# A change to a kernel

A Trainium2 kernel in raw Bass. Each change is traced through the code before it is run; then its result is given, and at the end why.

## The inputs

From the reference program:

~~~python
D_MODEL = 1024
BATCH = 1
SEQ = 256
DEPTH = 2
N_MIXERS = 2
N_ATTN_LAYERS = (DEPTH + 1) // 2
N_GDN_LAYERS = DEPTH // 2
D_FF = 2816
NORM_EPS = 1e-6
ATTN_Q_HEADS = 16
ATTN_KV_HEADS = 4
ATTN_HEAD_DIM = 64
ATTN_GROUP = ATTN_Q_HEADS // ATTN_KV_HEADS
WINDOW = 128
ATTN_BLOCK = 128
ROPE_DIM = ATTN_HEAD_DIM // 4
ROPE_THETA = 500000.0
ATTN_Q_W = ATTN_Q_HEADS * ATTN_HEAD_DIM
ATTN_KV_W = ATTN_KV_HEADS * ATTN_HEAD_DIM
ATTN_IN = ATTN_Q_W + 2 * ATTN_KV_W
GDN_HEADS = 8
GDN_DK = 128
GDN_DV = 128
GDN_CONV = 4
GDN_CHUNK = 64
GDN_QK_W = GDN_HEADS * GDN_DK
GDN_V_W = GDN_HEADS * GDN_DV
GDN_CONV_W = 2 * GDN_QK_W + GDN_V_W
GDN_IN = GDN_CONV_W + GDN_V_W + 2 * GDN_HEADS
kernel_name = "hybrid_swa_sink_gdn_macaron"
_drawn_inputs = setup_inputs
def setup_inputs(seed: int = 0) -> dict:
    key = jax.random.key(seed)
    ks = jax.random.split(key, 24)
    f32 = jnp.float32
    def nrm(k, shape, fan_in):
        return jax.random.normal(k, shape, f32) * (fan_in ** -0.5)
    def gain(k, shape):
        return 1.0 + 0.05 * jax.random.normal(k, shape, f32)
    x = jax.random.normal(ks[0], (BATCH, SEQ, D_MODEL), f32)
    positions = (jnp.arange(SEQ, dtype=jnp.int32)[None, :]
                 + jax.random.randint(ks[1], (BATCH, 1), 0, 4096, dtype=jnp.int32))
    dt = jnp.exp(jax.random.uniform(ks[17], (N_GDN_LAYERS, GDN_HEADS), f32, np.log(1e-3), np.log(1e-1)))
    return {
        "x": x,
        "positions": positions,
        "ffn1_norm": gain(ks[2], (DEPTH, D_MODEL)),
        "ffn1_w_gate_up": nrm(ks[3], (DEPTH, D_MODEL, 2 * D_FF), D_MODEL),
        "ffn1_w_down": nrm(ks[4], (DEPTH, D_FF, D_MODEL), D_FF),
        "mix_norm": gain(ks[5], (DEPTH, D_MODEL)),
        "ffn2_norm": gain(ks[6], (DEPTH, D_MODEL)),
        "ffn2_w_gate_up": nrm(ks[7], (DEPTH, D_MODEL, 2 * D_FF), D_MODEL),
        "ffn2_w_down": nrm(ks[8], (DEPTH, D_FF, D_MODEL), D_FF),
        "attn_w_in": nrm(ks[9], (N_ATTN_LAYERS, D_MODEL, ATTN_IN), D_MODEL),
        "attn_b_in": 0.02 * jax.random.normal(ks[10], (N_ATTN_LAYERS, ATTN_IN), f32),
        "attn_sinks": jax.random.normal(ks[11], (N_ATTN_LAYERS, ATTN_Q_HEADS), f32),
        "attn_w_out": nrm(ks[12], (N_ATTN_LAYERS, ATTN_Q_W, D_MODEL), ATTN_Q_W),
        "attn_b_out": 0.02 * jax.random.normal(ks[13], (N_ATTN_LAYERS, D_MODEL), f32),
        "gdn_w_in": nrm(ks[14], (N_GDN_LAYERS, D_MODEL, GDN_IN), D_MODEL),
        "gdn_conv_w": nrm(ks[15], (N_GDN_LAYERS, GDN_CONV, GDN_CONV_W), GDN_CONV),
        "gdn_A_log": jnp.log(jax.random.uniform(ks[16], (N_GDN_LAYERS, GDN_HEADS), f32, 1.0, 16.0)),
        "gdn_dt_bias": dt + jnp.log(-jnp.expm1(-dt)),
        "gdn_norm_w": gain(ks[18], (N_GDN_LAYERS, GDN_DV)),
        "gdn_w_out": nrm(ks[19], (N_GDN_LAYERS, GDN_V_W, D_MODEL), GDN_V_W),
        "final_norm": gain(ks[20], (D_MODEL,)),
    }
def setup_inputs(seed=0):
    import zlib
    import numpy as np
    out = dict(_drawn_inputs(seed))
    spreads = {}
    factors = {'gdn_norm_w': 2.681}
    for name, (base, spread) in spreads.items():
        noise = np.random.default_rng([zlib.crc32(name.encode()), seed]).standard_normal(out[name].shape)
        drawn = base * np.exp(spread * noise) if base else spread * noise
        out[name] = __import__('jax').numpy.asarray(drawn.astype(out[name].dtype))
    for name, factor in factors.items():
        out[name] = (out[name] * factor).astype(out[name].dtype)
    return out
~~~

## The kernel

This version passes the check below. Parts that the changes do not touch are left out, as marked.

~~~python
from contextlib import ExitStack
import numpy as np
import concourse.bass as bass
from concourse import mybir
ALU = mybir.AluOpType
ACT = mybir.ActivationFunctionType
F32 = mybir.dt.float32
F32R = mybir.dt.float32r
BF16 = mybir.dt.bfloat16
I32 = mybir.dt.int32
AX = mybir.AxisListType.X
P = 128
D = 1024
SEQ = 256
TT = SEQ // P
KT = D // P
DFF = 2816
FC = 256
NCH = DFF // FC
EPS = 1e-6
BANK = 512
UNIT = 2048
RING = 4
HQ, HKV, DH = 16, 4, 64
PAIRS = HQ // 2
ROT = 8
THETA = 500000.0
MASKED = -1e30
GH, DK = 8, 128
HG = 4
NG = GH // HG
CONV = 4
LEVELS = [2, 4, 8, 16, 32, 64]
GU_UNITS = 2 * NCH
DOWN_UNITS = DFF // (2 * P)
FFN_UNITS = GU_UNITS + DOWN_UNITS
ATT_IN_UNITS, OUT_UNITS = 6, D // (2 * P)
GDN_IN_UNITS = 4 * NG * 2
U_FFN = [0] * 4
U_FFN[0] = 0
U_ATT = U_FFN[0] + FFN_UNITS
U_ATT_OUT = U_ATT + ATT_IN_UNITS
U_FFN[1] = U_ATT_OUT + OUT_UNITS
U_FFN[2] = U_FFN[1] + FFN_UNITS
U_GDN = U_FFN[2] + FFN_UNITS
U_GDN_OUT = U_GDN + GDN_IN_UNITS
U_FFN[3] = U_GDN_OUT + OUT_UNITS
U_END = U_FFN[3] + FFN_UNITS
E_FFN, E_ATT, E_GDN = [0, 2, 3, 5], 1, 4
GDN_COLS = [part * D + g * HG * DK for g in range(NG) for part in range(4)]
ATT_COLS = [D, 0, BANK]
A_LOADS = G_LOADS = 4
GATE_G = 7
NORM_ROWS, CONV_ROWS = 2 * 3 * KT, CONV * 3 * D // P
def norm_col(e, kt):
    return (e % 3) * 2 * KT + (e // 3) * KT + kt
def quarters(e):
    if e in (0, E_GDN, 6):
        return [(t, half) for t in range(TT) for half in range(2)]
    return [(t, half) for half in range(2) for t in range(TT)]
RSTD_FFN, RSTD_ATT, RSTD_GDN, RSTD_FINAL = [1, 3, 4, 7], 2, 4, 7
RESIDUAL_UNIT = [U_ATT, U_FFN[1], U_FFN[2], U_GDN, U_FFN[3], U_END]
PHASE_UNIT = [U_FFN[0], U_ATT, U_FFN[1], U_FFN[2], U_GDN, U_FFN[3]]
POOL_UNITS = [U_GDN + 5 + 2 * n for n in range(4 * NG)]
def splits(u):
    by_pool = sum(v <= u for v in POOL_UNITS)
    return by_pool if u in POOL_UNITS else u + 1 - by_pool
ATT_BANKS = [(6, 7), (0, 1), (2, 3)]
HALF_PAIRS = PAIRS // 2
ITEMS = [(t, p) for c in range(2) for t in range(TT) for p in range(c * HALF_PAIRS, (c + 1) * HALF_PAIRS)]
FILLS = [f for i in range(0, len(ITEMS), 2)
         for f in ([(i, i + 1)] if ITEMS[i][0] == 0 else [(i,), (i + 1,)])]
ITEM_FILL = [n for n, items in enumerate(FILLS) for _ in items]
STEPS = len(ITEMS) + 3
PROBS = 4
Q_BIAS_STEP, Q_STEP = 5, 7
Q_FIRST, Q_PARTS = 10, [2, 1, 1, 1, 1]
OUT_FIRST, OUT_PARTS = 12, [1] * 6 + [2]
FIRST_FILLS = 6
Q_FILL = FIRST_FILLS + sum(items[-1] + 2 <= Q_STEP for items in FILLS)
FILL_NO = [FIRST_FILLS + n + (2 if items[-1] + 2 > Q_STEP else 0) for n, items in enumerate(FILLS)]
OUTS = [(c, t) for c in range(2) for t in range(TT)]
OUT_LAST = [max(i for i, (t1, p) in enumerate(ITEMS) if t1 == t and p // HALF_PAIRS == c) for c, t in OUTS]
OUT_PV = [ITEM_FILL[i] + 1 for i in OUT_LAST]
OUT_STEP = [i + 4 for i in OUT_LAST]
CONV_BANKS = [(0, 1), (2, 3), (6, 7)]
R_BANK, KK_BANK, QK_BANK = [2, 3], [6, 2], [7, 3]
Y_BANK, Z_BANK, ZT_BANK = [2, 3], [6, 0], [7, 1]
U_BANK, O_BANK, W_BANK, S_BANK, QS_BANK = [2, 6], [7, 3], 3, 6, 2
RHO, RK = 12, 13
FILL_Q, FILL_K, FILL_A, FILL_X, FILL_AQK, FILL_V, FILL_O, FILLS_G = range(0, 16, 2)
EVACS_G = 10
TWO_PI = 2 * np.pi
TURN = [6.28125, 0.001935302734375, TWO_PI - 6.28125 - 0.001935302734375]
ROUND = 12582912.0
PI_BELOW = 3.1415925
INV_FREQ = THETA ** (-np.arange(0, 2 * ROT, 2, dtype=np.float32) / (2 * ROT))
def build(nc, x, positions, ffn1_norm, ffn1_w_gate_up, ffn1_w_down, mix_norm, ffn2_norm,
# ... lines 99 to 101 left out
    with ctx:
        def sb(name, shape, dt=F32, where=ctx):
            return where.enter_context(nc.sbuf_tensor(name, shape, dt))
        def sem(name):
            return ctx.enter_context(nc.semaphore(name))
        sb("to_grid_0", [P, 96])
        x_sb = sb("x_sb", [P, TT, D])
        xT_hi = sb("xT_hi", [P, KT, SEQ], F32R)
        xT_lo = sb("xT_lo", [P, KT, SEQ], F32R)
        w_raw = [sb(f"w_raw{i}", [P, UNIT]) for i in range(RING)]
        w_hi = [sb(f"w_hi{i}", [P, UNIT], F32R) for i in range(RING)]
        w_lo = [sb(f"w_lo{i}", [P, UNIT], F32R) for i in range(RING)]
        y_sb = sb("y_sb", [P, TT, D])
        ident = sb("ident", [P, P])
        diag_rstd = sb("diag_rstd", [P, TT, P])
        norm_cols = sb("norm_cols", [P, NORM_ROWS])
# ... lines 118 to 160 left out
        with ExitStack() as gdn_mem:
# ... lines 162 to 183 left out
            with ExitStack() as late:
                gU = sb("gU", [P, TT, HG, P], F32, late)
                Lm = [sb(f"Lm{t}", [P, HG, P], F32, late) for t in range(TT)]
                AT = [sb(f"AT{t}", [P, HG, P], F32, late) for t in range(TT)]
                Y = [sb(f"Y{t}", [P, HG, P], F32, late) for t in range(TT)]
                X = [sb(f"X{t}", [P, HG, P], F32, late) for t in range(TT)]
                XT = [sb(f"XT{t}", [P, HG, P], F32, late) for t in range(TT)]
        bank = [ctx.enter_context(nc.psum_tensor(f"bank{i}", [P, BANK], F32)) for i in range(8)]
        ENTER_BANKS = [4, 2]
        ACC = [(6, 7), (0, 1)]
        GATE_UP = [(6, 7), (0, 1), (2, 3)]
        def gu_banks(j):
            return GATE_UP[0] if j == 0 else GATE_UP[1] if j % 2 else GATE_UP[2]
        raw_loaded = [sem(f"raw_loaded{i}") for i in range(RING)]
        first_hi = sem("first_hi")
        first_split = sem("first_split")
        hi_ready = sem("hi_ready")
        split_ready = sem("split_ready")
        pool_split = sem("pool_split")
        unit_done = sem("unit_done")
        x_loaded = [sem(f"x_loaded{t}") for t in range(TT)]
        rows_loaded = sem("rows_loaded")
        conv_loaded = sem("conv_loaded")
        ident_ready = sem("ident_ready")
        cols_psum = sem("cols_psum")
        cols_ready = sem("cols_ready")
# ... lines 210 to 212 left out
        xT_psum = sem("xT_psum")
        xT_hi_ready = sem("xT_hi_ready")
        xT_lo_ready = sem("xT_lo_ready")
# ... lines 216 to 302 left out
        def rounds(eng, f, body):
            if f == 0:
                body(0)
            with eng.Fori(1 if f == 0 else 0, (NCH - 1) // 2) as i:
                body(i)
        def wait_split(eng, u0, i=0):
            if u0 in POOL_UNITS:
                eng.wait_ge(pool_split, splits(u0))
            else:
                eng.wait_ge(split_ready, splits(u0) + 4 * i)
        def block_columns(ap, b, odd):
            return ap.rearrange("p (n h b) -> p n h b", h=2, b=b)[:, :, odd, :]
        def looped(i):
            return not isinstance(i, int)
        block = ctx.enter_context(nc.Block())
        def raw_wait(u0, i):
            return 32 * (u0 // RING + 1) + 32 * i
        @block.sync
        def _(sp):
            def load(u0, i, src):
                if u0 >= RING or looped(i):
                    wait_split(sp, u0 - RING, i)
                for half in range(2):
                    dst, s = src(half)
                    sp.dma_start(dst(w_raw[u0 % RING]), s).then_inc(raw_loaded[u0 % RING], 16)
            def gate_up(u0, i, w, kh, c):
                v = w.rearrange("(h t p) (g c n) -> h g c p t n", h=2, t=4, p=P, g=2, c=NCH)
                load(u0, i, lambda g: (
                    lambda raw: raw[:].rearrange("p (t g n) -> p t g n", t=4, g=2)[:, :, g, :], v[kh, g, c]))
                if u0 == 0:
                    load_x(1)
            def rows(u0, w, d):
                v = w.rearrange("(d t p) n -> d t p n", t=2, p=P)
                load(u0, 0, lambda t: (lambda raw: raw[:, t * D:(t + 1) * D], v[d, t]))
            def columns(u0, w, kh, col):
                v = w.rearrange("(h s t p) n -> h s p t n", h=2, s=2, t=2, p=P)
                load(u0, 0, lambda s: (
                    lambda raw: raw[:, s * D:(s + 1) * D].rearrange("p (t n) -> p t n", t=2),
                    v[kh, s][:, :, col:col + BANK]))
            def ffn(f, w_gu, w_down):
                u = U_FFN[f]
                for kh in range(2):
                    gate_up(u + kh, 0, w_gu, kh, 0)
                def two_chunks(i):
                    for c in range(2):
                        for kh in range(2):
                            gate_up(u + 2 + 2 * c + kh, i, w_gu, kh, 2 * i + 1 + c)
                rounds(sp, f, two_chunks)
                for d in range(DOWN_UNITS):
                    rows(u + GU_UNITS + d, w_down, d)
            def load_x(t):
                sp.dma_start(x_sb[:, t, :], x[0, t * P:(t + 1) * P, :]).then_inc(x_loaded[t], 16)
            load_x(0)
            for n, w in enumerate([ffn1_norm, mix_norm, ffn2_norm]):
                sp.dma_start(norm_rows[n * 2 * KT:(n + 1) * 2 * KT, :],
                             w.rearrange("l (t p) -> (l t) p", p=P)).then_inc(rows_loaded, 16)
            ffn(0, ffn1_w_gate_up[0], ffn1_w_down[0])
            for n, col in enumerate(ATT_COLS):
                for kh in range(2):
                    columns(U_ATT + 2 * n + kh, attn_w_in[0], kh, col)
            for d in range(OUT_UNITS):
                rows(U_ATT_OUT + d, attn_w_out[0], d)
            ffn(1, ffn2_w_gate_up[0], ffn2_w_down[0])
            ffn(2, ffn1_w_gate_up[1], ffn1_w_down[1])
            for n, col in enumerate(GDN_COLS):
                for kh in range(2):
                    columns(U_GDN + 2 * n + kh, gdn_w_in[0], kh, col)
            for d in range(OUT_UNITS):
                rows(U_GDN_OUT + d, gdn_w_out[0], d)
            ffn(3, ffn2_w_gate_up[1], ffn2_w_down[1])
            for t in range(TT):
                for half in range(2):
                    at = slice(half * BANK, (half + 1) * BANK)
                    sp.wait_ge(y_ready, 2 * t + half + 1)
                    sp.dma_start(out[0, t * P:(t + 1) * P, at], y_sb[:, t, at]).then_inc(out_stored, 16)
            sp.wait_ge(out_stored, 16 * 2 * TT)
        @block.gpsimd
        def _(pool):
            steps = [0]
            def after(ins):
                steps[0] += 1
                ins.then_inc(pool_step, 1)
                pool.wait_ge(pool_step, steps[0])
# ... lines 386 to 400 left out
            def rotate(v, t, heads):
                r1, r2 = v[:, :, 0:ROT], v[:, :, ROT:2 * ROT]
                sin, cos = sincos[:, 0, t, 0:heads, :], sincos[:, 1, t, 0:heads, :]
                m = [r[:, 0:heads, :] for r in rot]
                pool.tensor_tensor(m[0], r1, cos, ALU.mult)
                pool.tensor_tensor(m[1], r2, sin, ALU.mult)
                pool.tensor_tensor(m[2], r2, cos, ALU.mult)
                after(pool.tensor_tensor(m[3], r1, sin, ALU.mult))
                pool.tensor_tensor(r1, m[0], m[1], ALU.subtract)
                return pool.tensor_tensor(r2, m[2], m[3], ALU.add)
# ... lines 411 to 454 left out
            def split_lo(u):
                pool.wait_ge(hi_ready, u + 1)
                pool.tensor_tensor(w_lo[u % RING][:], w_raw[u % RING][:], w_hi[u % RING][:].bitcast(F32),
                                   ALU.subtract).then_inc(pool_split, 1)
            def decay_rows(g):
                for t in range(TT):
                    for h in range(HG):
                        z = pool.tensor_scalar(gU[:, t, h, :], upper[:], gates[:, 1, t, HG * g + h:HG * g + h + 1],
                                               None, ALU.mult)
                    z.then_inc(gU_ready, 1)
# ... lines 465 to 486 left out
        def _(act):
            def split_hi(u0, i=0):
                act.wait_ge(raw_loaded[u0 % RING], raw_wait(u0, i))
                if u0 >= RING:
                    act.wait_ge(unit_done, u0 - RING + 1 + 4 * i)
                act.activation(w_hi[u0 % RING][:], w_raw[u0 % RING][:], ACT.Copy).then_inc(hi_ready, 1)
            def square(e, t, src, junk):
                act.activation(junk, src, ACT.Square, accum_out=ssq[:, t:t + 1]).then_inc(ssq_ready, 1)
            def root(n, cols=slice(0, TT)):
                act.wait_ge(inv_ready, n)
                act.activation(rstd[:, cols], inv_ms[:, cols], ACT.Sqrt).then_inc(rstd_ready, 1)
            def enter_hi(e, ns=range(4)):
                for n in ns:
                    t, half = quarters(e)[n]
                    act.wait_ge(xT_psum, 4 * e + n + 1)
                    for j in range(4):
                        kt = 4 * half + j
                        z = act.activation(xT_hi[:, kt, t * P:(t + 1) * P],
                                           bank[ENTER_BANKS[t] + half][:, j * P:(j + 1) * P], ACT.Copy,
                                           scale=norm_cols[:, norm_col(e, kt):norm_col(e, kt) + 1])
                    z.then_inc(xT_hi_ready, 1)
            def hT_hi_part(f, j, i):
                act.wait_ge(hT_psum, NCH * f + j + 1 + 2 * i)
                act.activation(hT_hi[:, bass.ds((j + 2 * i) * BANK, BANK)], bank[4 + j % 2][:],
                               ACT.Copy).then_inc(hT_hi_ready, 1)
            def gate_chunk(f, j, i, before):
                u, c = U_FFN[f] + 2 * j, NCH * f + j
                act.wait_ge(unit_done, u + 2 + 4 * i)
                for t in range(TT):
                    if c >= 2 or looped(i):
                        act.wait_ge(h_ready, 2 * (c - 2) + t + 1 + 4 * i)
                    act.activation(silu_g[j % 2][:, t, :], bank[gu_banks(j)[t]][:, 0:FC], ACT.Silu,
                                   scale=rstd[:, t:t + 1]).then_inc(silu_ready, 1)
                split_hi(u + 4, i)
                if before:
                    hT_hi_part(f, j - 1, i)
                split_hi(u + 5, i)
            def ffn(f):
                e, u = E_FFN[f], U_FFN[f]
                if f == 0:
                    enter_hi(e, range(1, 2))
                    split_hi(1)
                    enter_hi(e, range(2, 4))
                    split_hi(2)
                else:
                    enter_hi(e)
                for t in range(TT):
                    square(e, t, x_sb[:, t, :], y_sb[:, t, :])
                split_hi(u + RING - 1)
                if f == 3:
                    act.wait_ge(unit_done, U_FFN[3])
                    act.dma_start(final_w[:], final_norm.rearrange("(o n) -> o n", o=1).broadcast_to([P, D])
                                  ).then_inc(final_loaded, 16)
                root(RSTD_FFN[f])
                act.wait_ge(rstd_ready, RSTD_FFN[f])
                gate_chunk(f, 0, 0, False)
                if f == 0:
                    act.wait_ge(cols_psum, 2)
                    act.activation(conv_cols[:], bank[5][:, 0:CONV_ROWS], ACT.Copy).then_inc(conv_cols_ready, 1)
                def two_chunks(i):
                    gate_chunk(f, 1, i, True)
                    gate_chunk(f, 2, i, True)
                rounds(act, f, two_chunks)
                for d in range(DOWN_UNITS - 1):
                    if u + GU_UNITS + d + RING < U_END:
                        split_hi(u + GU_UNITS + d + RING)
                    if d == 0:
                        hT_hi_part(f, NCH - 1, 0)
            act.dma_start(conv_rows,
                          gdn_conv_w[0].rearrange("j (t p) -> (j t) p", p=P)).then_inc(conv_loaded, 16)
            act.wait_ge(cols_psum, 1)
            act.activation(norm_cols[:], bank[0][:, 0:NORM_ROWS], ACT.Copy).then_inc(cols_ready, 1)
            act.wait_ge(cols_ready, 1)
            act.wait_ge(raw_loaded[0], raw_wait(0, 0))
            for j in range(4):
                at = slice(j * BANK, (j + 1) * BANK)
                act.activation(w_hi[0][:, at], w_raw[0][:, at], ACT.Copy).then_inc(first_hi if j < 3 else hi_ready, 1)
                if j == 0:
                    enter_hi(0, range(1))
            ffn(0)
            enter_hi(E_ATT)
            act.wait_ge(unit_done, U_ATT)
            act.dma_start(b_in[:], attn_b_in[0:1, :].broadcast_to([P, 3 * BANK])).then_inc(a_loaded, 16)
            act.dma_start(b_out[:], attn_b_out[0:1, :].broadcast_to([P, D])).then_inc(a_loaded, 16)
            act.dma_start(sink[:], attn_sinks[0:1, :].broadcast_to([P, HQ])).then_inc(a_loaded, 16)
# ... lines 572 to 578 left out
            act.activation(sincos[:].rearrange("p s t h r -> p (s t h r)"),
                           ang[:].rearrange("p s t a -> p (s t a)"), ACT.Sin).then_inc(rope_ready, 1)
            def att_evac(f, dst, src):
                act.wait_ge(a_fill, f + 1)
                act.activation(dst, src, ACT.Copy).then_inc(a_evac, 1)
            split_hi(U_ATT + 4)
            split_hi(U_ATT + 5)
# ... lines 586 to 590 left out
            def q_evac(c, f0):
                for t in range(TT):
                    att_evac(f0 + t, qT[:, 4 * c:4 * c + 4, t * P:(t + 1) * P],
                             bank[4 + (f0 + t) % 2][:].rearrange("p (k n) -> p k n", k=4))
# ... lines 595 to 660 left out
            def squares(g, f, row, signal):
                t = f % 2
                act.wait_ge(g_fill, FILLS_G * g + f + 1)
                for h in range(HG):
                    z = act.activation(Lm[t][:, h, :], bank[4 + f % 2][:, h * DK:(h + 1) * DK], ACT.Square,
                                       accum_out=sc[:, row, t, h:h + 1])
                z.then_inc(signal, 1)
            def g_copy(g, f, dst):
                act.wait_ge(g_fill, FILLS_G * g + f + 1)
                act.activation(dst, bank[4 + f % 2][:].rearrange("p (h n) -> p h n", h=HG),
                               ACT.Copy).then_inc(g_evac_act, 1)
            def copy(ready, value, dst, b, signal):
                act.wait_ge(ready, value)
                act.activation(dst, bank[b][:].rearrange("p (h n) -> p h n", h=HG), ACT.Copy).then_inc(signal, 1)
            for g in range(NG):
                def b_and_a():
                    act.wait_ge(ba_psum, 1)
                    act.activation(ba_T[:], bank[6][:, 0:SEQ], ACT.Copy).then_inc(ba_ready, 1)
                def k_squares():
                    for t in range(TT):
                        squares(g, FILL_K + t, 1, kq_ssq)
# ... lines 682 to 736 left out
                for t in range(TT):
                    act.wait_ge(g_fill, FILLS_G * g + FILL_O + t + 1)
                    act.activation(g_oT_hi[:, HG * g:HG * (g + 1), t * P:(t + 1) * P],
                                   bank[4 + t][:].rearrange("p (h n) -> p h n", h=HG),
                                   ACT.Copy).then_inc(o_hi_ready, 1)
            for d in range(OUT_UNITS - 1):
                split_hi(U_GDN_OUT + d + RING)
# ... lines 744 to 750 left out
        def _(dve):
            steps = [0]
            def after(ins):
                steps[0] += 1
                ins.then_inc(vec_step, 1)
                dve.wait_ge(vec_step, steps[0])
            def split_lo(u0, i=0):
                dve.wait_ge(hi_ready, u0 + 1 + 4 * i)
                dve.tensor_tensor(w_lo[u0 % RING][:], w_raw[u0 % RING][:], w_hi[u0 % RING][:].bitcast(F32),
                                  ALU.subtract).then_inc(split_ready, 1)
            def residual(e, n, factor):
                t, half = quarters(e)[n]
                if n < 3:
                    dve.wait_ge(acc_done, 3 * (e - 1) + n + 1)
                else:
                    dve.wait_ge(unit_done, RESIDUAL_UNIT[e - 1])
                dve.scalar_tensor_tensor(x_sb[:, t, half * BANK:(half + 1) * BANK], bank[ACC[t][half]][:],
                                         factor, x_sb[:, t, half * BANK:(half + 1) * BANK],
                                         ALU.mult, ALU.add).then_inc(resid_ready, 1)
            def enter_lo(e, n):
                t, half = quarters(e)[n]
                dve.wait_ge(xT_hi_ready, 4 * e + n + 1)
                for j in range(4):
                    kt = 4 * half + j
                    z = dve.scalar_tensor_tensor(
                        xT_lo[:, kt, t * P:(t + 1) * P], bank[ENTER_BANKS[t] + half][:, j * P:(j + 1) * P],
                        norm_cols[:, norm_col(e, kt):norm_col(e, kt) + 1],
                        xT_hi[:, kt, t * P:(t + 1) * P].bitcast(F32), ALU.mult, ALU.subtract)
                z.then_inc(xT_lo_ready, 1)
            def inverse_rms(count, cols=slice(0, TT)):
                dve.wait_ge(ssq_ready, count)
                after(dve.tensor_scalar(mean_sq[:, cols], ssq[:, cols], 1.0 / D, EPS, ALU.mult, ALU.add))
                dve.reciprocal(inv_ms[:, cols], mean_sq[:, cols]).then_inc(inv_ready, 1)
            def hT_lo_part(f, j, i):
                dve.wait_ge(hT_hi_ready, NCH * f + j + 1 + 2 * i)
                at = bass.ds((j + 2 * i) * BANK, BANK)
                dve.tensor_tensor(hT_lo[:, at], bank[4 + j % 2][:], hT_hi[:, at].bitcast(F32),
                                  ALU.subtract).then_inc(hT_lo_ready, 1)
            def gate_chunk(f, j, i, before):
                u, c = U_FFN[f] + 2 * j, NCH * f + j
# ... lines 791 to 801 left out
            def enter(e, factor, scaled=False):
                if scaled:
                    for t in range(TT):
                        for half in range(2):
                            residual(e, 2 * t + half, factor)
                        inverse_rms(TT * e + t + 1, slice(t, t + 1))
                        dve.wait_ge(rstd_ready, RSTD_GDN + t + 1)
                        dve.tensor_scalar(diag_rstd[:, t, :], ident[:], rstd[:, t:t + 1], None,
                                          ALU.mult).then_inc(diag_ready, 1)
                    for n in range(4):
                        enter_lo(e, n)
                    split_lo(PHASE_UNIT[e] + 2)
                else:
                    if e:
                        for n in range(3):
                            residual(e, n, factor)
                        enter_lo(e, 0)
                    enter_lo(e, 1)
                    if e:
                        residual(e, 3, factor)
                    else:
                        split_lo(1)
                    enter_lo(e, 2)
                    enter_lo(e, 3)
                    split_lo(PHASE_UNIT[e] + 2)
                    inverse_rms(TT * (e + 1))
            def ffn(f, factor):
                u = U_FFN[f]
                enter(E_FFN[f], factor)
                split_lo(u + RING - 1)
                dve.wait_ge(rstd_ready, RSTD_FFN[f])
                gate_chunk(f, 0, 0, False)
                def two_chunks(i):
                    gate_chunk(f, 1, i, True)
                    gate_chunk(f, 2, i, True)
                rounds(dve, f, two_chunks)
                for d in range(DOWN_UNITS - 2):
                    if u + GU_UNITS + d + RING < U_END:
                        split_lo(u + GU_UNITS + d + RING)
                    if d == 0:
                        hT_lo_part(f, NCH - 1, 0)
            dve.wait_ge(cols_ready, 1)
            for j in range(4):
                at = slice(j * BANK, (j + 1) * BANK)
                if j < 3:
                    dve.wait_ge(first_hi, j + 1)
                else:
                    dve.wait_ge(hi_ready, 1)
                dve.tensor_tensor(w_lo[0][:, at], w_raw[0][:, at], w_hi[0][:, at].bitcast(F32),
                                  ALU.subtract).then_inc(first_split if j < 3 else split_ready, 1)
                if j == 0:
                    enter_lo(0, 0)
            ffn(0, None)
            enter(E_ATT, 0.5)
            split_lo(U_ATT + RING - 1)
# ... lines 857 to 872 left out
            after(dve.tensor_scalar(ang[:, 1], ang[:, 1], TWO_PI / 4, None, ALU.add))
            dve.tensor_scalar(ang[:], ang[:], PI_BELOW, -PI_BELOW, ALU.min, ALU.max).then_inc(angle_ready, 1)
            dve.wait_ge(unit_done, U_ATT + 2)
            dve.wait_ge(a_zero, 1)
# ... lines 877 to 886 left out
            def q_bias(c):
                dve.wait_ge(unit_done, U_ATT + 4 + 2 * c)
                for t in range(TT):
                    dve.scalar_tensor_tensor(y_sb[:, t, c * BANK:(c + 1) * BANK], bank[ATT_BANKS[1 + c][t]][:], rstd[:, t:t + 1],
                                             b_in[:, c * BANK:(c + 1) * BANK], ALU.mult,
                                             ALU.add).then_inc(q_biased, 1)
# ... lines 893 to 958 left out
            def gate(ins):
                gsteps[0] += 1
                ins.then_inc(gate_dve, 1)
                return gsteps[0]
            def flat(heads):
                return heads[:].rearrange("p h n -> p (h n)")
            def narrow(b, size):
                return bank[b][:, 0:HG * P // 2].rearrange("p (m b) -> p m b", b=size)
            gsteps = [0]
            for g in range(NG):
# ... lines 969 to 1079 left out
                for t in range(TT):
                    dve.wait_ge(o_hi_ready, 4 + TT * g + t + 1)
                    dst = slice(t * P, (t + 1) * P)
                    dve.tensor_tensor(g_oT_lo[:, HG * g:HG * (g + 1), dst],
                                      bank[4 + t][:].rearrange("p (h n) -> p h n", h=HG),
                                      g_oT_hi[:, HG * g:HG * (g + 1), dst].bitcast(F32),
                                      ALU.subtract).then_inc(o_lo_ready, 1)
            for d in range(OUT_UNITS - 2):
                split_lo(U_GDN_OUT + d + RING)
# ... lines 1089 to 1100 left out
        def _(pe):
            def products(out_ap, a, b, start, stop, **kw):
                pe.matmul(out_ap, a[0], b[0], start=start, stop=False, **kw)
                pe.matmul(out_ap, a[0], b[1], start=False, stop=False, **kw)
                return pe.matmul(out_ap, a[1], b[0], start=False, stop=stop, **kw)
            def xT(kt, t):
                at = slice(t * P, (t + 1) * P)
                return xT_hi[:, kt, at], xT_lo[:, kt, at]
            def ring(u0, at):
                return w_hi[u0 % RING][:, at], w_lo[u0 % RING][:, at]
            def enter(e, n):
                t, half = quarters(e)[n]
                if e == 0:
                    pe.wait_ge(x_loaded[t], 16)
                elif e == E_GDN:
                    pe.wait_ge(diag_ready, t + 1)
                else:
                    pe.wait_ge(resid_ready, 4 * (e - 1) + n + 1)
                for j in range(4):
                    kt = 4 * half + j
                    dst = bank[ENTER_BANKS[t] + half][:, j * P:(j + 1) * P]
                    src = x_sb[:, t, kt * P:(kt + 1) * P]
                    if e == E_GDN:
                        z = pe.matmul(dst, src, diag_rstd[:, t, :], start=True, stop=True)
                    else:
                        z = pe.transpose(dst, src, ident[:])
                z.then_inc(xT_psum, 1)
            def in_unit(u0, i, kh, banks, e=None):
                if u0 or looped(i):
                    wait_split(pe, u0, i)
                for t in range(TT):
                    if e is not None:
                        pe.wait_ge(xT_lo_ready, 4 * e + quarters(e).index((t, kh)) + 1)
                    for j in range(4):
                        if u0 == 0 and not looped(i) and t == 0:
                            if j < 3:
                                pe.wait_ge(first_split, j + 1)
                            else:
                                wait_split(pe, u0)
                        z = products(bank[banks[t]][:], xT(4 * kh + j, t), ring(u0, slice(j * BANK, (j + 1) * BANK)),
                                     start=(kh == 0 and j == 0), stop=(kh == 1 and j == 3))
                        if e == 0 and kh == 0 and t == 0 and j >= 2:
                            enter(e, j)
                    if t == TT - 1:
                        z.then_inc(unit_done, 1)
                    if e and kh == 0:
                        enter(e, 2 + t)
            def gate_chunk(f, j, i):
                u, c = U_FFN[f] + 2 * j, NCH * f + j
                if j and (c >= 2 or looped(i)):
                    pe.wait_ge(h_ready, 2 * (c - 1) + 4 * i)
                for kh in range(2):
                    in_unit(u + kh, i, kh, gu_banks(j), E_FFN[f] if j == 0 else None)
            def h_transposes(f, j, i):
                c = NCH * f + j
                pe.wait_ge(h_ready, 2 * c + 2 + 4 * i)
                for k in range(2):
                    for t in range(TT):
                        z = pe.transpose(bank[4 + j % 2][:, k * SEQ + t * P:k * SEQ + (t + 1) * P],
                                         h_row[j % 2][:, t, k * P:(k + 1) * P], ident[:])
                z.then_inc(hT_psum, 1)
# ... lines 1162 to 1183 left out
            def hT(kt, t):
                at = slice(kt * SEQ + t * P, kt * SEQ + (t + 1) * P)
                return hT_hi[:, at], hT_lo[:, at]
            def ffn(f, e_next):
                gate_chunk(f, 0, 0)
                if f == 0:
                    pe.wait_ge(conv_loaded, 16)
                    pe.transpose(bank[5][:, 0:CONV_ROWS], conv_rows,
                                 ident[0:CONV_ROWS, 0:CONV_ROWS]).then_inc(cols_psum, 1)
                def two_chunks(i):
                    gate_chunk(f, 1, i)
                    h_transposes(f, 0, i)
                    gate_chunk(f, 2, i)
                    h_transposes(f, 1, i)
                rounds(pe, f, two_chunks)
                for d in range(DOWN_UNITS):
                    out_unit(U_FFN[f] + GU_UNITS, d, DOWN_UNITS, hT,
                             lambda kt, t: pe.wait_ge(hT_lo_ready, NCH * f + kt // 2 + 1), e_next)
                    if d == 1:
                        h_transposes(f, NCH - 1, 0)
            pe.wait_ge(ident_ready, 1)
            pe.wait_ge(rows_loaded, 16 * 3)
            pe.transpose(bank[0][:, 0:NORM_ROWS], norm_rows, ident[0:NORM_ROWS, 0:NORM_ROWS]).then_inc(cols_psum, 1)
            for n in range(2):
                enter(0, n)
            ffn(0, E_ATT)
            def a_bank(f):
                if f >= 2:
                    pe.wait_ge(a_evac, f - 1)
                return bank[4 + f % 2]
            def a_fill4(f, sources):
                b = a_bank(f)
                for n, s in enumerate(sources):
                    z = pe.transpose(b[:, n * P:(n + 1) * P], s, ident[:])
                z.then_inc(a_fill, 1)
            def q_part(ms):
                for m in ms:
                    kh, t, j = m // 8, m // 4 % 2, m % 4
                    if m % 8 == 0:
                        wait_split(pe, U_ATT + 4 + kh)
                    z = products(bank[ATT_BANKS[2][t]][:], xT(4 * kh + j, t),
                                 ring(U_ATT + 4 + kh, slice(j * BANK, (j + 1) * BANK)),
                                 start=(kh == 0 and j == 0), stop=(kh == 1 and j == 3))
                    if m % 8 == 7:
                        z.then_inc(unit_done, 1)
            def att_o(kt, t):
                at = slice(t * P, (t + 1) * P)
                return a_oT_hi[:, kt, at], a_oT_lo[:, kt, at]
            def out_part(ms):
                for m in ms:
                    d, half, j = m // 4, m // 2 % 2, m % 2
                    if m == 0:
                        pe.wait_ge(o_lo_ready, 2)
                    if m % 4 == 0:
                        wait_split(pe, U_ATT_OUT + d)
                    products(bank[ACC[1][half]][:], att_o(2 * d + j, 1),
                             ring(U_ATT_OUT + d, slice(j * D + half * BANK, j * D + (half + 1) * BANK)),
                             start=(m % 2 == 0 and d == 0), stop=False)
            def q_fills(c, f):
                for t in range(TT):
                    pe.wait_ge(q_rot, 2 * c + t + 1)
                    a_fill4(f + t, [y_sb[:, t, c * BANK + m * P:c * BANK + (m + 1) * P] for m in range(4)])
# ... lines 1246 to 1337 left out
            def heads(b, a, m, ready=None):
                for h in range(HG):
                    z = pe.matmul(bank[b][:, h * P:(h + 1) * P], a(h), m(h), start=True, stop=True)
                return z
            def half_heads(to, a, m, b, odd):
                for h in range(HG):
                    z = pe.matmul(bank[to][:, h * P // 2:(h + 1) * P // 2].rearrange("p (n b) -> p n b", b=b),
                                  a[:, h, :], block_columns(m[:, h, :], b, odd), start=True, stop=True)
                return z
            def o_transposes(g):
                for t in range(TT):
                    pe.wait_ge(O_final, TT * g + t + 1)
                    g_transposes(g, FILL_O + t, lambda t, h: Lm[t][:, h, :])
# ... lines 1351 to 1454 left out
            def gdn_o(kt, t):
                at = slice(t * P, (t + 1) * P)
                return g_oT_hi[:, kt, at], g_oT_lo[:, kt, at]
# ... lines 1458 to 1464 left out
_INS = ["x", "positions", "ffn1_norm", "ffn1_w_gate_up", "ffn1_w_down", "mix_norm", "ffn2_norm",
# ... lines 1466 to 1468 left out
_OUT = (1, SEQ, D)
def kernel(**inputs):
# ... lines 1471 to 1474 left out
    for name in _INS:
        a = np.ascontiguousarray(inputs[name])
        arrays[f"in_{name}"] = a
        args.append(nc.dram_tensor(f"in_{name}", a.shape, mybir.dt.from_np(a.dtype), kind="ExternalInput").ap())
    args.append(nc.dram_tensor("out_0", _OUT, F32, kind="ExternalOutput").ap())
# ... lines 1480 to 1483 left out
~~~

## The check

Each version is built for the chip and then run in the instruction-level simulator with its race detector on. The run must end, and the outputs must be finite and agree with the reference within bounds. A version can fail by a data race, a semaphore race, a deadlock, NaN or inf, wrong values, a read of memory that it has not written, or a refusal by the build. The simulator fills memory that was never written with NaN and refuses most reads of bytes that still belong to an earlier tile.

## Change 1, to the kernel above

~~~diff
--- before.py
+++ after.py
@@ -21,6 +21,7 @@
 BANK = 512
 UNIT = 2048
 RING = 4
+FIRST = 3
 HQ, HKV, DH = 16, 4, 64
 PAIRS = HQ // 2
 ROT = 8
@@ -55,7 +56,7 @@
 def norm_col(e, kt):
     return (e % 3) * 2 * KT + (e // 3) * KT + kt
 def quarters(e):
-    if e in (0, E_GDN, 6):
+    if e in (E_GDN, 6):
         return [(t, half) for t in range(TT) for half in range(2)]
     return [(t, half) for half in range(2) for t in range(TT)]
 RSTD_FFN, RSTD_ATT, RSTD_GDN, RSTD_FINAL = [1, 3, 4, 7], 2, 4, 7
@@ -195,13 +196,16 @@
         def gu_banks(j):
             return GATE_UP[0] if j == 0 else GATE_UP[1] if j % 2 else GATE_UP[2]
         raw_loaded = [sem(f"raw_loaded{i}") for i in range(RING)]
+        part_loaded = [[sem(f"part_loaded{u}_{j}") for j in range(4)] for u in range(FIRST)]
         first_hi = sem("first_hi")
         first_split = sem("first_split")
+        part_hi = sem("part_hi")
+        part_split = sem("part_split")
         hi_ready = sem("hi_ready")
         split_ready = sem("split_ready")
         pool_split = sem("pool_split")
         unit_done = sem("unit_done")
-        x_loaded = [sem(f"x_loaded{t}") for t in range(TT)]
+        x_loaded = [[sem(f"x_loaded{t}_{half}") for half in range(2)] for t in range(TT)]
         rows_loaded = sem("rows_loaded")
         conv_loaded = sem("conv_loaded")
         ident_ready = sem("ident_ready")
@@ -316,7 +320,7 @@
             return not isinstance(i, int)
         block = ctx.enter_context(nc.Block())
         def raw_wait(u0, i):
-            return 32 * (u0 // RING + 1) + 32 * i
+            return 32 * (u0 // RING + (0 if u0 % RING < FIRST else 1)) + 32 * i
         @block.sync
         def _(sp):
             def load(u0, i, src):
@@ -329,8 +333,10 @@
                 v = w.rearrange("(h t p) (g c n) -> h g c p t n", h=2, t=4, p=P, g=2, c=NCH)
                 load(u0, i, lambda g: (
                     lambda raw: raw[:].rearrange("p (t g n) -> p t g n", t=4, g=2)[:, :, g, :], v[kh, g, c]))
-                if u0 == 0:
-                    load_x(1)
+            def first_part(u0, j):
+                v = ffn1_w_gate_up[0].rearrange("(h t p) (g c n) -> h t c p g n", h=2, t=4, p=P, g=2, c=NCH)
+                sp.dma_start(w_raw[u0][:, j * BANK:(j + 1) * BANK].rearrange("p (g n) -> p g n", g=2),
+                             v[u0 % 2, j, u0 // 2]).then_inc(part_loaded[u0][j], 16)
             def rows(u0, w, d):
                 v = w.rearrange("(d t p) n -> d t p n", t=2, p=P)
                 load(u0, 0, lambda t: (lambda raw: raw[:, t * D:(t + 1) * D], v[d, t]))
@@ -341,21 +347,34 @@
                     v[kh, s][:, :, col:col + BANK]))
             def ffn(f, w_gu, w_down):
                 u = U_FFN[f]
-                for kh in range(2):
-                    gate_up(u + kh, 0, w_gu, kh, 0)
+                if f:
+                    for kh in range(2):
+                        gate_up(u + kh, 0, w_gu, kh, 0)
                 def two_chunks(i):
                     for c in range(2):
                         for kh in range(2):
-                            gate_up(u + 2 + 2 * c + kh, i, w_gu, kh, 2 * i + 1 + c)
+                            if u + 2 + 2 * c + kh >= FIRST or looped(i):
+                                gate_up(u + 2 + 2 * c + kh, i, w_gu, kh, 2 * i + 1 + c)
                 rounds(sp, f, two_chunks)
                 for d in range(DOWN_UNITS):
                     rows(u + GU_UNITS + d, w_down, d)
-            def load_x(t):
-                sp.dma_start(x_sb[:, t, :], x[0, t * P:(t + 1) * P, :]).then_inc(x_loaded[t], 16)
-            load_x(0)
-            for n, w in enumerate([ffn1_norm, mix_norm, ffn2_norm]):
-                sp.dma_start(norm_rows[n * 2 * KT:(n + 1) * 2 * KT, :],
-                             w.rearrange("l (t p) -> (l t) p", p=P)).then_inc(rows_loaded, 16)
+            def load_x(t, half):
+                at = slice(half * BANK, (half + 1) * BANK)
+                sp.dma_start(x_sb[:, t, at], x[0, t * P:(t + 1) * P, at]).then_inc(x_loaded[t][half], 16)
+            load_x(0, 0)
+            first_part(0, 0)
+            first_part(0, 1)
+            load_x(1, 0)
+            first_part(0, 2)
+            first_part(0, 3)
+            load_x(0, 1)
+            first_part(1, 0)
+            first_part(1, 1)
+            load_x(1, 1)
+            first_part(1, 2)
+            first_part(1, 3)
+            for j in range(4):
+                first_part(2, j)
             ffn(0, ffn1_w_gate_up[0], ffn1_w_down[0])
             for n, col in enumerate(ATT_COLS):
                 for kh in range(2):
@@ -490,6 +509,12 @@
                 if u0 >= RING:
                     act.wait_ge(unit_done, u0 - RING + 1 + 4 * i)
                 act.activation(w_hi[u0 % RING][:], w_raw[u0 % RING][:], ACT.Copy).then_inc(hi_ready, 1)
+            def parts_hi(u0):
+                for j in range(4):
+                    act.wait_ge(part_loaded[u0][j], 16)
+                    at = slice(j * BANK, (j + 1) * BANK)
+                    act.activation(w_hi[u0][:, at], w_raw[u0][:, at], ACT.Copy).then_inc(
+                        part_hi if j < 3 else hi_ready, 1)
             def square(e, t, src, junk):
                 act.activation(junk, src, ACT.Square, accum_out=ssq[:, t:t + 1]).then_inc(ssq_ready, 1)
             def root(n, cols=slice(0, TT)):
@@ -524,10 +549,10 @@
             def ffn(f):
                 e, u = E_FFN[f], U_FFN[f]
                 if f == 0:
-                    enter_hi(e, range(1, 2))
-                    split_hi(1)
-                    enter_hi(e, range(2, 4))
-                    split_hi(2)
+                    enter_hi(e, range(1, 3))
+                    parts_hi(1)
+                    enter_hi(e, range(3, 4))
+                    parts_hi(2)
                 else:
                     enter_hi(e)
                 for t in range(TT):
@@ -552,17 +577,22 @@
                         split_hi(u + GU_UNITS + d + RING)
                     if d == 0:
                         hT_hi_part(f, NCH - 1, 0)
+            for n, w in enumerate([ffn1_norm, mix_norm, ffn2_norm]):
+                act.dma_start(norm_rows[n * 2 * KT:(n + 1) * 2 * KT, :],
+                              w.rearrange("l (t p) -> (l t) p", p=P)).then_inc(rows_loaded, 16)
             act.dma_start(conv_rows,
                           gdn_conv_w[0].rearrange("j (t p) -> (j t) p", p=P)).then_inc(conv_loaded, 16)
             act.wait_ge(cols_psum, 1)
             act.activation(norm_cols[:], bank[0][:, 0:NORM_ROWS], ACT.Copy).then_inc(cols_ready, 1)
             act.wait_ge(cols_ready, 1)
-            act.wait_ge(raw_loaded[0], raw_wait(0, 0))
+            act.wait_ge(xT_psum, 1)
             for j in range(4):
+                act.activation(xT_hi[:, j, 0:P], bank[ENTER_BANKS[0]][:, j * P:(j + 1) * P], ACT.Copy,
+                               scale=norm_cols[:, norm_col(0, j):norm_col(0, j) + 1]).then_inc(
+                                   first_hi if j < 3 else xT_hi_ready, 1)
+                act.wait_ge(part_loaded[0][j], 16)
                 at = slice(j * BANK, (j + 1) * BANK)
                 act.activation(w_hi[0][:, at], w_raw[0][:, at], ACT.Copy).then_inc(first_hi if j < 3 else hi_ready, 1)
-                if j == 0:
-                    enter_hi(0, range(1))
             ffn(0)
             enter_hi(E_ATT)
             act.wait_ge(unit_done, U_ATT)
@@ -758,6 +788,15 @@
                 dve.wait_ge(hi_ready, u0 + 1 + 4 * i)
                 dve.tensor_tensor(w_lo[u0 % RING][:], w_raw[u0 % RING][:], w_hi[u0 % RING][:].bitcast(F32),
                                   ALU.subtract).then_inc(split_ready, 1)
+            def parts_lo(u0):
+                for j in range(4):
+                    at = slice(j * BANK, (j + 1) * BANK)
+                    if j < 3:
+                        dve.wait_ge(part_hi, 3 * (u0 - 1) + j + 1)
+                    else:
+                        dve.wait_ge(hi_ready, u0 + 1)
+                    dve.tensor_tensor(w_lo[u0][:, at], w_raw[u0][:, at], w_hi[u0][:, at].bitcast(F32),
+                                      ALU.subtract).then_inc(part_split if j < 3 else split_ready, 1)
             def residual(e, n, factor):
                 t, half = quarters(e)[n]
                 if n < 3:
@@ -816,14 +855,17 @@
                         for n in range(3):
                             residual(e, n, factor)
                         enter_lo(e, 0)
-                    enter_lo(e, 1)
-                    if e:
+                        enter_lo(e, 1)
                         residual(e, 3, factor)
+                        enter_lo(e, 2)
+                        enter_lo(e, 3)
+                        split_lo(PHASE_UNIT[e] + 2)
                     else:
-                        split_lo(1)
-                    enter_lo(e, 2)
-                    enter_lo(e, 3)
-                    split_lo(PHASE_UNIT[e] + 2)
+                        enter_lo(e, 1)
+                        enter_lo(e, 2)
+                        parts_lo(1)
+                        enter_lo(e, 3)
+                        parts_lo(2)
                     inverse_rms(TT * (e + 1))
             def ffn(f, factor):
                 u = U_FFN[f]
@@ -844,13 +886,19 @@
             for j in range(4):
                 at = slice(j * BANK, (j + 1) * BANK)
                 if j < 3:
-                    dve.wait_ge(first_hi, j + 1)
+                    dve.wait_ge(first_hi, 2 * j + 1)
                 else:
+                    dve.wait_ge(xT_hi_ready, 1)
+                z = dve.scalar_tensor_tensor(xT_lo[:, j, 0:P], bank[ENTER_BANKS[0]][:, j * P:(j + 1) * P],
+                                             norm_cols[:, norm_col(0, j):norm_col(0, j) + 1],
+                                             xT_hi[:, j, 0:P].bitcast(F32), ALU.mult, ALU.subtract)
+                if j < 3:
+                    dve.wait_ge(first_hi, 2 * j + 2)
+                else:
+                    z.then_inc(xT_lo_ready, 1)
                     dve.wait_ge(hi_ready, 1)
                 dve.tensor_tensor(w_lo[0][:, at], w_raw[0][:, at], w_hi[0][:, at].bitcast(F32),
                                   ALU.subtract).then_inc(first_split if j < 3 else split_ready, 1)
-                if j == 0:
-                    enter_lo(0, 0)
             ffn(0, None)
             enter(E_ATT, 0.5)
             split_lo(U_ATT + RING - 1)
@@ -1111,7 +1159,7 @@
             def enter(e, n):
                 t, half = quarters(e)[n]
                 if e == 0:
-                    pe.wait_ge(x_loaded[t], 16)
+                    pe.wait_ge(x_loaded[t][half], 16)
                 elif e == E_GDN:
                     pe.wait_ge(diag_ready, t + 1)
                 else:
@@ -1126,21 +1174,24 @@
                         z = pe.transpose(dst, src, ident[:])
                 z.then_inc(xT_psum, 1)
             def in_unit(u0, i, kh, banks, e=None):
-                if u0 or looped(i):
+                by_parts = u0 < FIRST and not looped(i)
+                if not by_parts:
                     wait_split(pe, u0, i)
                 for t in range(TT):
-                    if e is not None:
+                    if e is not None and (e or kh or t):
                         pe.wait_ge(xT_lo_ready, 4 * e + quarters(e).index((t, kh)) + 1)
                     for j in range(4):
-                        if u0 == 0 and not looped(i) and t == 0:
-                            if j < 3:
+                        if by_parts and t == 0:
+                            if j < 3 and u0 == 0:
                                 pe.wait_ge(first_split, j + 1)
+                            elif j < 3:
+                                pe.wait_ge(part_split, 3 * (u0 - 1) + j + 1)
                             else:
                                 wait_split(pe, u0)
                         z = products(bank[banks[t]][:], xT(4 * kh + j, t), ring(u0, slice(j * BANK, (j + 1) * BANK)),
                                      start=(kh == 0 and j == 0), stop=(kh == 1 and j == 3))
-                        if e == 0 and kh == 0 and t == 0 and j >= 2:
-                            enter(e, j)
+                        if e == 0 and kh == 0 and t == 0 and j != 1:
+                            enter(e, max(j, 1))
                     if t == TT - 1:
                         z.then_inc(unit_done, 1)
                     if e and kh == 0:
@@ -1201,11 +1252,15 @@
                              lambda kt, t: pe.wait_ge(hT_lo_ready, NCH * f + kt // 2 + 1), e_next)
                     if d == 1:
                         h_transposes(f, NCH - 1, 0)
+            def warm(count):
+                for n in range(count):
+                    pe.transpose(bank[5][:, 0:P], ident[:], ident[:])
             pe.wait_ge(ident_ready, 1)
+            warm(14)
             pe.wait_ge(rows_loaded, 16 * 3)
             pe.transpose(bank[0][:, 0:NORM_ROWS], norm_rows, ident[0:NORM_ROWS, 0:NORM_ROWS]).then_inc(cols_psum, 1)
-            for n in range(2):
-                enter(0, n)
+            enter(0, 0)
+            warm(6)
             ffn(0, E_ATT)
             def a_bank(f):
                 if f >= 2:
~~~

### Trace

1. The hunks, in order.
 - `FIRST = 3` is added. `quarters(0)` becomes half-major: (0,0), (1,0), (0,1), (1,1).
 - New semaphores are `part_loaded[3][4]`, `part_hi`, `part_split` and `x_loaded[t][half]`.
 - `raw_wait` drops 32 for slots 0 to 2.
 - SP: units 0, 1 and 2 load as four parts each, x loads as four quarters, and the norm loads leave this queue.
 - ACT: `parts_hi`, a new order in `ffn`, the norm-row DMAs, and an opening loop that alternates `xT_hi` and `w_hi`.
 - DVE: `parts_lo`, a new order in `enter`, and an opening loop that alternates `xT_lo` and `w_lo`.
 - PE: `enter` waits per quarter, `in_unit` waits by parts, and `warm` writes bank 5.

2. Layout of the parts. The old load views raw as `p (t g n)`, so t = j occupies columns j*512 to j*512+511 in g, n order. `first_part` writes `[:, j * BANK:(j + 1) * BANK]` as `p (g n)` from `v[u0 % 2, j, u0 // 2]`. Unit 0 gets h 0, chunk 0; unit 1 gets h 1, chunk 0; unit 2 gets h 0, chunk 1. These are the old sources, and both sides are [128, 2, 256]. Every byte of `w_raw[0..2]` is written once.

3. Does any raw load go missing or get counted twice? For f = 0, `two_chunks(0)` visits units 2, 3, 4, 5 and skips only 2. Unit 3 puts 32 on `raw_loaded[3]`, and `raw_wait(3,0)` is 32. Unit 4 is the first load on slot 0, and `raw_wait(4,0)` = 32*(1+0) = 32. Unit 6 comes as u0 = 2, i = 1; ACT waits `raw_wait(6,0)` = 32, the slot's first total. Unit 7 waits 64 on slot 3, its second load. Later trips add 32 per i. SP's wait before unit 6 is `splits(-2) + 4` = 3, which is unit 2's split. The counts agree.

4. The opening pipeline. ACT raises `first_hi` to 1 (xT 0), 2 (w 0), 3, 4, 5, 6; at j = 3 it raises `xT_hi_ready` to 1 and `hi_ready` to 1. DVE waits 1, 2, then 3, 4, then 5, 6, then those two. ACT holds `part_loaded[0][j]` at 16 before each w read, and `cols_ready` precedes both engines' use of `norm_cols`. ACT's `xT_psum` wait covers bank 4, and DVE inherits that through `first_hi`.

5. PE drops its `xT_lo_ready` wait for unit 0, t = 0. Are the xT columns covered? At j < 3 PE waits `first_split` j+1, signalled by `w_lo` part j, which DVE issues after `xT_lo` column j. The Trainium skill calls the VectorE queue strict FIFO and says the next op starts once the pipe empties unless it is not held; its stale-read warning concerns a consumer with no semaphore. Here the consumer waits on the later op's semaphore, which follows the earlier write on the same queue. At j = 3 `wait_split(pe, 0)` asks `split_ready` 1, signalled after `xT_lo` 3. `xT_hi` is covered because DVE read it.

6. Deadlock across the quarters. PE runs `enter(0,0)` before `ffn`, then inside unit 0, t = 0, enters 1 after j = 0, 2 after j = 2 and 3 after j = 3 (`max(j, 1)` with j != 1). The opening ACT loop needs only `xT_psum` 1, so PE's j = 0 to 3 all proceed. ACT then takes n = 1 and 2 (values 2 and 3), unit 1's parts, n = 3 (value 4), unit 2's parts. DVE takes lo 1, lo 2, parts 1, lo 3, parts 2, the same order. PE at unit 0, t = 1 needs `xT_lo_ready` 2; unit 1 needs 3 for t = 0 and 4 for t = 1. No cycle appears.

7. `part_hi` runs 1 to 3 for unit 1 and 4 to 6 for unit 2; DVE waits 3*(u0-1)+j+1, and `part_split` uses the same numbers on PE. The last part raises `hi_ready` and `split_ready` to 2, then 3, and `split_lo(3)` takes `split_ready` to 4. For unit 2, `e` is None, so neither entry branch fires. The counts of the later units are therefore unchanged.

8. Are x and the norm rows present before their readers? PE waits `x_loaded[t][half]` before each transpose quarter. `square` reads all of `x_sb` after ACT has waited `xT_psum` 4, which follows all four loads. `norm_rows` still gets three DMAs and PE still waits 48; they come from ACT, which has HWDGE.

9. Bank 5 has new writers. `warm(14)` and `warm(6)` read `ident` after `ident_ready` and write only bank 5, which nobody reads then. `enter(0,2)` overwrites it on the same PE queue, where the Trainium skill states matmuls complete in program order. The later conv transpose follows PE's `xT_lo_ready` 3, so both quarter readers are finished. Quarter 1 goes to bank 2 and quarter 3 to bank 3; chunk 0 accumulates in 6 and 7; bank 0 is reused only after `cols_ready` has led to a DVE split.

10. Bank 4 is now shared more finely. Formerly ACT read all four columns of quarter 0 before `enter_lo(0,0)` began. Now `first_hi` 1 releases DVE's read of columns 0 to 127, while ACT later reads columns 128 to 255 with no wait on DVE. Can they overlap? Between two ACT reads of bank 4 lies a 512-column weight copy plus a `part_loaded` wait. DVE's read of column j+1 also follows its own 512-column subtraction, so its start falls within ACT's copy of part j+1, and its tail may come close to ACT's read of column j+2.

11. What that pair means. Both accesses are reads of disjoint columns, so no value depends on their order and no data race in the ordinary sense exists. The Trainium skill, however, says ScalarE-read against VectorE-read on one bank and quadrant collides when simultaneous. The printed lines put no edge between them. Whether a run reports it rests on overlap or on the detector counting reads against reads. No PE write to bank 4 is in flight: its next one is a transpose of `h_row`, after all these readers.

12. Remaining legality. The new ACT and DVE instructions use the operand kinds of `enter_hi`, `enter_lo` and the splits. Sixteen named semaphores are net new; the printed lines give no total near the 256 on the core, of which some are reserved.

13. Weighing. Counts, layouts, order and coverage all close. The riskiest new access is `xT_lo` read without its own wait, closed by `first_split`. The unordered read pair on bank 4 is a possible fault, not a certain one. The forecast is a pass, with a bank conflict as the main alternative.

Verdict before the run: it passes the check (chance of passing: 68 in 100).

### Result

The version failed with a data race.

~~~text
PsumBankConflict: PSUM bank conflict (core 0): DVE READ(bank4) and the earlier Activation READ(bank4) both use PSUM bank 4, partitions 0-31, and nothing orders them: the earlier instruction is Activation instruction #12 and engine DVE is only synchronized with Activation instructions through #6.
Prior Instruction I-791 : ACT Activation out=[dt.float32r@xT_hi_set+768:[[2048, 128], [1, 128]]] in=[dt.float32@bank4_set+384:[[512, 128], [1, 128]], 0, dt.float32@norm_cols_set+3:[[48, 128], [1, 1]], 0] func=ActivationFunctionType.Copy  update:S[xT_hi_ready]++1
Current Instruction I-1957 : DVE TensorScalarPtr wait:S[first_hi]>=1 out=[dt.float32r@xT_lo_set:[[2048, 128], [1, 128]]] in=[dt.float32@bank4_set:[[512, 128], [1, 128]], dt.float32@norm_cols_set:[[48, 128], [1, 1]], dt.float32@xT_hi_set:[[2048, 128], [1, 128]]] op0=AluOpType.mult reverse0=False op1=AluOpType.subtract reverse1=False apply_transpose=False is_tensor_scalar_addr=False is_scalar_tensor_tensor=True is_tensor_tensor_scan=False negate_second_output=False 
~~~

## Trying a fix

Steps 10 and 11 found this unordered pair: I-1957 is DVE's `xT_lo` column 0 read after `first_hi` 1, and I-791 is ACT's bank 4 column 3 read. The repair must order all four ACT reads before DVE's first, which one `xT_hi_ready` handover supplies.

~~~diff
--- before.py
+++ after.py
@@ -586,9 +586,6 @@
             act.activation(norm_cols[:], bank[0][:, 0:NORM_ROWS], ACT.Copy).then_inc(cols_ready, 1)
             act.wait_ge(cols_ready, 1)
-            act.wait_ge(xT_psum, 1)
+            enter_hi(0, range(1))
             for j in range(4):
-                act.activation(xT_hi[:, j, 0:P], bank[ENTER_BANKS[0]][:, j * P:(j + 1) * P], ACT.Copy,
-                               scale=norm_cols[:, norm_col(0, j):norm_col(0, j) + 1]).then_inc(
-                                   first_hi if j < 3 else xT_hi_ready, 1)
                 act.wait_ge(part_loaded[0][j], 16)
                 at = slice(j * BANK, (j + 1) * BANK)
@@ -884,17 +881,10 @@
                         hT_lo_part(f, NCH - 1, 0)
             dve.wait_ge(cols_ready, 1)
+            enter_lo(0, 0)
             for j in range(4):
                 at = slice(j * BANK, (j + 1) * BANK)
                 if j < 3:
-                    dve.wait_ge(first_hi, 2 * j + 1)
+                    dve.wait_ge(first_hi, j + 1)
                 else:
-                    dve.wait_ge(xT_hi_ready, 1)
-                z = dve.scalar_tensor_tensor(xT_lo[:, j, 0:P], bank[ENTER_BANKS[0]][:, j * P:(j + 1) * P],
-                                             norm_cols[:, norm_col(0, j):norm_col(0, j) + 1],
-                                             xT_hi[:, j, 0:P].bitcast(F32), ALU.mult, ALU.subtract)
-                if j < 3:
-                    dve.wait_ge(first_hi, 2 * j + 2)
-                else:
-                    z.then_inc(xT_lo_ready, 1)
                     dve.wait_ge(hi_ready, 1)
                 dve.tensor_tensor(w_lo[0][:, at], w_raw[0][:, at], w_hi[0][:, at].bitcast(F32),
~~~

`enter_hi` signals `xT_hi_ready` 1 after ACT's fourth bank 4 read, and `enter_lo(0, 0)` waits for it, so the pair is ordered. `first_hi` now counts 1 to 3 for the weight parts alone. Every `xT_lo` column precedes `first_split` 1, so PE's dropped wait stays covered, and no wait cycle appears. Quarters 1 to 3 already use this handover. The remaining risk is a second fault among the new loads or the bank 5 writes. Chance of passing: 87 in 100.

The patched version passed the check.

The run confirms that one handover orders every bank 4 read pair; it was not run on a chip. The patch cures the fault and gives up the interleaving of `xT_hi` and `xT_lo` blocks with unit 0's weight parts. "The repair must order all four ACT reads before DVE's first" is too strong: a wait by ACT on DVE before each return to the bank would order the pairs too. "Steps 10 and 11 found this unordered pair" is also too strong: step 10 found neighbouring blocks of the bank unordered, while the message names DVE's read of block 0 and ACT's read of block 3. No other printed place needs mending.

## Why change 1 failed

The rule is the Trainium skill's, on the PSUM page: ScalarE and VectorE in one bank and quadrant at once collide, two reads included, even at disjoint columns. Before the change `enter_hi(0, range(1))` made all its reads before its single `z.then_inc(xT_hi_ready, 1)`, and `enter_lo(0, 0)` waited for that.

On a chip an overlap returns wrong data and error 1004; whether these reads overlap in time is not run.

The trace in hindsight. Step 11 went wrong. It named the right bank and found no edge, then set the finding aside: "no data race in the ordinary sense exists", resting on "overlap or on the detector counting reads against reads". The skill page cited in that same step includes reads, and the result reports the bank conflict as a data race. The missing order was certain from the printed lines, so step 13's "order" did not close, and the pair was more than "a possible fault" as that step ranks it.

Step 10 leaned on timing: that a DVE read's start "falls within ACT's copy of part j+1" follows from no wait. It also looked only at nearby blocks, whereas block 0 against block 3 is equally unordered.

The removed call `enter_lo(0, 0)` showed the protection, and the patched version brings it back with `enter_hi(0, range(1))`.

The other counts recheck, including sixteen new semaphores and the raw totals.

To carry over. When a change splits one signal after several PSUM reads into a signal per column block, check whether the first engine returns to that bank without waiting for the second. By the skill's bank and quadrant rule, two reads by different engines that nothing orders can collide even at disjoint columns, and the check reports them as a conflict.
